# A change to a kernel

A Trainium2 kernel in raw Bass. Each change is traced through the code before it is run; then its result is given, and at the end why.

## The inputs

From the reference program:

~~~python
D_MODEL = 1024
BATCH = 1
SEQ = 1024
DEPTH = 2
GRID_W = 64
CTX_LEN = 256
N_MIXERS = 4
EPS = 1e-6
ROPE_THETA = 10000.0
BLOCK = 128
N_FOURIER_GROUPS = 4
FOURIER_GROUP = D_MODEL // N_FOURIER_GROUPS
CONV_WIDTH = 3
MLA_HEADS = 16
MLA_Q_RANK = 256
MLA_KV_RANK = 128
MLA_NOPE = 128
MLA_ROPE = 64
MLA_V = 128
MLA_SCALE = (MLA_NOPE + MLA_ROPE) ** -0.5
GQA_Q_HEADS = 16
GQA_KV_HEADS = 4
GQA_GROUP = GQA_Q_HEADS // GQA_KV_HEADS
GQA_HEAD_DIM = 64
GQA_SCALE = GQA_HEAD_DIM ** -0.5
WINDOW = 128
N_EXPERTS = 16
N_EXPERT_GROUPS = 4
EXPERTS_PER_GROUP = N_EXPERTS // N_EXPERT_GROUPS
TOP_K = 2
EXPERT_FF = 256
N_FOURIER_LAYERS = (DEPTH + 3) // N_MIXERS
N_CONV_LAYERS = (DEPTH + 2) // N_MIXERS
N_MLA_LAYERS = (DEPTH + 1) // N_MIXERS
N_GQA_LAYERS = DEPTH // N_MIXERS
kernel_name = "hybrid_interleaved_diffusion_backbone"
~~~

The reference program's inputs, by name, type and shape:

~~~text
x: float32 [1, 1024, 1024]
c: float32 [1, 1024]
ctx: float32 [1, 256, 1024]
c_ctx: float32 [1024]
w_ada: float32 [2, 1024, 6144]
b_ada: float32 [2, 6144]
norm_mix: float32 [2, 1024]
norm_ffn: float32 [2, 1024]
fourier_w_out: float32 [1, 1024, 1024]
conv_w_in: float32 [1, 1024, 3072]
conv_w: float32 [1, 3, 1024]
conv_w_out: float32 [1, 1024, 1024]
mla_w_in: float32 [0, 1024, 448]
mla_q_norm: float32 [0, 256]
mla_kv_norm: float32 [0, 128]
mla_w_uq: float32 [0, 256, 3072]
mla_w_ukv: float32 [0, 128, 4096]
mla_q_gain: float32 [0, 192]
mla_k_gain: float32 [0, 192]
mla_w_out: float32 [0, 2048, 1024]
gqa_w_in: float32 [0, 1024, 1536]
gqa_q_gain: float32 [0, 64]
gqa_k_gain: float32 [0, 64]
gqa_sink: float32 [0, 16]
gqa_w_out: float32 [0, 1024, 1024]
router_w: float32 [1024, 16]
router_bias: float32 [16]
moe_w_gate: float32 [2, 16, 1024, 256]
moe_w_up: float32 [2, 16, 1024, 256]
moe_w_down: float32 [2, 16, 256, 1024]
~~~

## The kernel

This version passes the check below. Parts that the changes do not touch are left out, as marked.

~~~python
import numpy as np
from contextlib import ExitStack
import concourse.bass as bass
from concourse import mybir
P = 128
SEQ, D = 1024, 1024
NT = SEQ // P
NC = D // P
BANK = 512
GROUPS, GROUP = 4, 256
EXPERTS, EGROUPS, PER_GROUP, TOP = 16, 4, 4, 2
FF = 256
PAIRS = SEQ * TOP
MAX_SLOTS = (PAIRS + EXPERTS * (P - 1)) // P
ADA = 6 * D
ADA_BLOCK = 256
N_ADA = ADA // ADA_BLOCK
EPS = 1e-6
TILES = [(1, 2), (257, 2), (513, 2), (769, 2), (2, 4), (514, 4), (4, 8), (0, 8)]
N_FOLD = 384
# ... lines 21 to 35 left out
C_IDENT, C_ONES, C_LOWER, C_ROW = 0, 128, 256, 384
# ... lines 37 to 52 left out
def backbone(nc, x, c, w_ada, b_ada, norm_mix, norm_ffn, fourier_w_out, conv_w_in, conv_w, conv_w_out,
# ... lines 54 to 58 left out
    def sem(name):
        return top.enter_context(nc.semaphore(name))
    def width(shape):
        n = 4
        for k in shape[1:]:
            n *= k
        return n
    class Region:
        def __init__(self, start):
            self.at = start
        def put(self, name, shape, dt=f32):
            t = nc.alloc_sbuf_tensor_at(name, shape, dt, offset=self.at)
            self.at += (width(shape) + 31) // 32 * 32
            return t
# ... lines 73 to 76 left out
    X = keep.put("X", [P, NT, D])
    XS = [keep.put(f"XS{i}", [P, D]) for i in range(2)]
    ROWS = keep.put("ROWS", [P, 4, D])
    G1, GS2, SH2, G2 = (ROWS[:, i, :] for i in range(4))
    K = keep.put("K", [P, N_CONST])
    ident, ones, lower = (K[:, a:a + P] for a in (C_IDENT, C_ONES, C_LOWER))
    RW = keep.put("RW", [P, NC, EXPERTS])
# ... lines 84 to 86 left out
    SC = keep.put("SC", [P, NC])
    NM = keep.put("NM", [P, 2, NC])
    AC = keep.put("AC", [P, 3, NC])
    SHS = keep.put("SHS", [P, 2, GROUPS])
    SS, VAR, SD, RS, RT = (keep.put(n, [P, NT]) for n in ("SS", "VAR", "SD", "RS", "RT"))
    TOKI = keep.put("TOKI", [P, MAX_SLOTS], u32)
    WOF = keep.put("WOF", [P, MAX_SLOTS])
# ... lines 94 to 96 left out
    ada_at = keep.at
    ACC = keep.put("ACC", [P, ADA])
    WA = [keep.put(f"WA{i}", [P, NC, ADA_BLOCK]) for i in range(2)]
    fourier_at = keep.at
    NF = keep.put("NF", [P, D])
    phase = keep.at
    PT = Region(base).put("PT", [P, NC, 2, N_FREQ])
    r = Region(base + width(PT.shape))
    FAB = r.put("FAB", [P, 2, D])
    FAA = r.put("FAA", [P, 2, D])
    r = Region(fourier_at)
    XN = r.put("XN", [P, NT, D])
    fold_at = r.at
    FB = r.put("FB", [P, 4, D])
    fa_at = r.at
    FA = r.put("FA", [P, 4, D])
    TB = r.put("TB", [P, N_TABLE])
    ef_at = r.at
    EF = [r.put(f"EF{i}", [P, 2, 2, N_FREQ]) for i in range(2)]
    assert r.at <= base + width(arena.shape) - 32, (r.at - base, width(arena.shape))
    r = Region(fa_at)
    FAAB = r.put("FAAB", [P, D])
    FAAA = r.put("FAAA", [P, D])
    WAE = Region(ef_at).put("WAE", [P, 2, NC, ADA_BLOCK])
    FT = Region(fourier_at).put("FT", [P, NC, SEQ])
    WF = Region(fold_at).put("WF", [P, NC, D])
    VS = Region(ada_at - width(SQ.shape)).put("VS", [P, 2, N_FOLD])
    r = Region(phase)
    WGU = [r.put(f"WGU{i}", [P, NC, 2 * FF]) for i in range(2)]
    WD = [r.put(f"WD{i}", [P, FF // P, D]) for i in range(2)]
    slots_at = r.at
    XG = [r.put(f"XG{i}", [P, D]) for i in range(2)]
    XT = [r.put(f"XT{i}", [P, NC, P]) for i in range(2)]
    YO = [r.put(f"YO{i}", [P, D]) for i in range(2)]
# ... lines 131 to 146 stand in the diff
    ZT = r.put("ZT", [P, NC, SEQ])
    WIN = [r.put(f"WIN{i}", [P, NC, 3, P]) for i in range(2)]
    CB = [r.put(f"CB{i}", [P, BANK]) for i in range(2)]
    U = r.put("U", [P, SEQ + 2])
    Z = Region(base + width(X.shape)).put("Z", [P, SEQ])
    assert r.at <= base + width(arena.shape) - 32, (r.at - base, width(arena.shape))
    BB = Region(base + width(X.shape) + width(Z.shape)).put("BB", [P, SEQ])
    XN2 = Region(zt_at).put("XN2", [P, NT, D])
    WOUT = Region(phase).put("WOUT", [P, NC, D])
    PS = top.enter_context(nc.psum_tensor("PS", [P, 8, BANK], f32))
    def bank(i, n=1):
        return PS[:, i:i + n, :].rearrange("p b n -> p (b n)")
    h_dram = [nc.dram_tensor(f"h_dram{i}", [SEQ, D], f32, kind="Internal").ap() for i in range(2)]
    y_dram = [nc.dram_tensor(f"y_dram{i}", [MAX_SLOTS * P, D], f32, kind="Internal").ap() for i in range(2)]
    consts_in, small_in, c_in, tables_in = sem("consts_in"), sem("small_in"), sem("c_in"), sem("tables_in")
    bias_in, norm_row_in, out_done = (
        sem(n) for n in ("bias_in", "norm_row_in", "out_done"))
    wf_in = [sem(f"wf_in{i}") for i in range(GROUPS)]
    wout_in = [sem(f"wout_in{i}") for i in range(4)]
    x_in = [sem(f"x_in{i}") for i in range(4)]
    res_in = [sem(f"res_in{i}") for i in range(NT)]
    wa_in = [sem(f"wa_in{i}") for i in range(4)]
    win_in = [sem(f"win_in{i}") for i in range(2)]
    h_stored = [sem(f"h_stored{i}") for i in range(4)]
    gathered = [[sem(f"gathered{layer}_{i}") for i in range(2)] for layer in range(2)]
# ... lines 172 to 178 stand in the diff
     gu_mm, silu_g, he_ready, he_tr, heT_ready, yd_mm, yo_ready, added, xn2_ready, conv_tr, hT_act,
     hT_dve, cin_mm, cb_ready, bb_ready, u_ready, z_ready, u_zero) = (
        sem(n) for n in ("pt_scaled rs_ready scaled acc_clear wa_used silu_c sq_done var_ready sd_ready folds cols_mm cols_ready step1_mm "
                         "pt_act pt_dve ef_ready step2_mm vs_ready ft_act ft_dve rows_mm row_evac y_mm x_ready "
                         "h_ready h_tr hT_ready router_mm logits_sig mask_ready rank_mm hot_ready table_mm routed "
                         "xt_tr xt_act xt_dve gu_mm silu_g he_ready he_tr heT_ready yd_mm yo_ready added "
                         "xn2_ready conv_tr hT_act hT_dve cin_mm cb_ready bb_ready u_ready z_ready u_zero").split())
# ... lines 186 to 191 stand in the diff
    WA_ALL = [WA[0][:], WA[1][:], WAE[:, 0], WAE[:, 1]]
    ALWAYS = PAIRS // P // 2
    SLOTS_OF = [(MAX_SLOTS + 1) // 2, MAX_SLOTS // 2]
    def ada_columns(layer, b):
# ... lines 196 to 201 left out
    def _(sp):
        sp.dma_start(K[:], constants).then_inc(consts_in, 16)
        xv = x_rows.rearrange("(t p) d -> p t d", p=P)
        for q in range(4):
            sp.dma_start(XN[:, q, :], xv[:, q, :]).then_inc(x_in[q], 16)
            sp.dma_start(XN[:, q + 4, :], xv[:, q + 4, :]).then_inc(x_in[q], 16)
        sp.dma_start(TB[:], tables).then_inc(tables_in, 16)
        for b in range(ADA_MIXER):
            if b >= 4:
                sp.wait_ge(wa_used, b - 3)
            load_ada(sp, 0, b, b % 4)
        for par in range(2):
            sp.wait_ge(wa_used, ADA_MIXER - 3 + par)
            load_ada(sp, 0, ADA_MIXER + par, par)
        with sp.Fori(ADA_MIXER // 2 + 1, N_ADA // 2) as i:
            for par in range(2):
                sp.wait_ge(wa_used, 2 * i + par - 1)
# ... lines 219 to 221 left out
        def load_gate_up(layer, e, par):
            for j, w in enumerate((moe_w_gate, moe_w_up)):
                src = w[layer].rearrange("e d f -> (e d) f")[ds(e * D, D), :].rearrange("(c p) f -> p c f", p=P)
                sp.dma_start(WGU[par][:, :, j * FF:(j + 1) * FF], src).then_inc(wgu_in[par], 16)
        def load_down(layer, e, par):
            src = moe_w_down[layer].rearrange("e f d -> (e f) d")[ds(e * FF, FF), :].rearrange("(f p) d -> p f d", p=P)
            sp.dma_start(WD[par][:], src).then_inc(wd_in[par], 16)
        def store_y(layer, s, par):
            sp.dma_start(y_dram[layer][ds(s * P, P), :], YO[par][:]).then_inc(y_stored[par], 16)
        def slot(layer, s, par, first=False, load2=True, load1=True):
# ... lines 232 to 244 left out
        for layer in range(2):
            for m in range(NT):
                sp.wait_ge(h_ready, layer * NT + m + 1)
                sp.dma_start(h_dram[layer][m * P:(m + 1) * P, :], H[m % 4][:]).then_inc(h_stored[m % 4], 16)
            sp.wait_ge(routed, layer + 1)
# ... lines 250 to 257 left out
            def skip_pair(i):
                sp.wait_ge(yo_ready, 2 * i + layer * MAX_SLOTS)
                for par in range(2):
# ... lines 261 to 265 left out
                    sp.wait_ge(y_stored[par], i * 16 + n * 16)
# ... lines 267 to 272 left out
            if layer == 0:
                with sp.Fori(0, ADA_MIXER // 2) as i:
                    for k in range(2):
                        slot(layer, 2 * i + (1 + k), 1 - k)
                        sp.wait_ge(wa_used, 2 * i + (N_ADA + k - 1))
# ... lines 278 to 286 left out
            with sp.Else():
                sp.wait_ge(wd_in[0], (PAIR_LOOPS + 1 + layer * SLOTS_OF[0]) * 16)
                sp.sem_inc(wd_in[0], 16)
                sp.wait_ge(yo_ready, 2 * PAIR_LOOPS + layer * MAX_SLOTS)
                for s in range(2 * PAIR_LOOPS, MAX_SLOTS):
                    sp.wait_ge(y_stored[s % 2], (s // 2 + layer * SLOTS_OF[s % 2]) * 16)
                    store_y(layer, s, s % 2)
            if layer == 0:
                def load_win(j, par):
                    src = conv_w_in[0].rearrange("(c p) (s n) -> p c s n", p=P, s=3)
                    for s in range(3):
                        sp.dma_start(WIN[par][:, :, s, :], src[:, :, s, ds(j * P, P)]).then_inc(win_in[par], 16)
                def load_ada_pair(j):
                    for k in range(2):
# ... lines 301 to 307 stand in the diff
                    for k in range(2):
                        sp.wait_ge(cin_mm, 4 * i + (2 * k - 2))
                        load_win(2 * i + k, k)
                        load_ada_pair(2 * i + (k - 1))
                load_ada_pair(NC - 1)
                sp.wait_ge(cin_mm, 2 * NC)
                for q in range(4):
                    sp.dma_start(WOUT[:, 2 * q:2 * q + 2, :],
                                 conv_w_out[0, 2 * q * P:2 * (q + 1) * P, :].rearrange("(j p) n -> p j n", p=P)
                                 ).then_inc(wout_in[q], 16)
        for m, (first, step) in enumerate(TILES):
            sp.wait_ge(added, 2 * NT + 2 * (m + 1))
            sp.dma_start(out_rows[ds(first, P, step=step), :], X[:, m, :]).then_inc(out_done, 16)
        sp.wait_ge(out_done, 16 * NT)
    @block.gpsimd
    def _(pool):
# ... lines 324 to 335 left out
        for layer in range(2):
# ... lines 337 to 341 left out
            pool.wait_ge(routed, layer + 1)
# ... lines 343 to 351 left out
                with pool.If(used > 2 * i):
                    for s in slots:
                        slot(layer, s, s % 2)
            for par in range(2):
# ... lines 356 to 366 stand in the diff
        def link(ins):
            count[0] += 1
            ins.then_inc(act_step, 1)
            act.wait_ge(act_step, count[0])
        with nc.allow_non_contiguous_dma(reason="vectors by channel, a few KB"):
            act.dma_start(CC[:], c[0].rearrange("(p k) -> p k", k=NC)).then_inc(c_in, 16)
            for i in range(2):
                act.dma_start(NM[:, i, :], norm_mix[i].rearrange("(k p) -> p k", p=P)).then_inc(small_in, 16)
            act.dma_start(RW[:], router_w.rearrange("(k p) e -> p k e", p=P)).then_inc(small_in, 16)
            act.dma_start(RB[:], router_bias.partition_broadcast(P)).then_inc(small_in, 16)
            for t in range(3):
# ... lines 378 to 395 stand in the diff
        def pt_evac(dt):
            act.wait_ge(step1_mm, dt + 1)
            nc.scalar.activation(PT[:, dt, :, 0:256], bank(dt % 2).rearrange("p (s n) -> p s n", s=2),
                                 ACT.Copy).then_inc(pt_act, 1)
# ... lines 400 to 427 left out
        for ch in range(4, NC):
            mix_evac(ch)
        act.wait_ge(ef_ready, GROUPS)
        for m, (first, step) in enumerate(TILES):
            act.dma_start(X[:, m, :], x_rows[ds(first, P, step=step), :]).then_inc(res_in[m], 16)
        def row_evac_act(n, row, b):
            act.wait_ge(rows_mm, n)
# ... lines 435 to 459 stand in the diff
                nc.scalar.activation(XT[par][:, 0:4, :].rearrange("p c n -> p (c n)"), bank(0),
                                     ACT.Copy).then_inc(xt_act, 1)
            def slot(s, par, more=True):
                b = layer * MAX_SLOTS
# ... lines 464 to 478 left out
            act.wait_ge(routed, layer + 1)
            used = slots_used(act)
            done = layer * MAX_SLOTS + 2
            with act.Fori(ALWAYS, PAIR_LOOPS) as i:
# ... lines 483 to 485 left out
                with act.Else():
                    act.wait_ge(xt_act, 2 * i + done)
# ... lines 488 to 490 left out
                slot(MAX_SLOTS - 2, 1)
                slot(MAX_SLOTS - 1, 0, more=False)
            with act.Else():
                act.wait_ge(xt_act, 2 * PAIR_LOOPS + done)
# ... lines 495 to 504 stand in the diff
                                         scale=AC[:, 1, ch:ch + 1], bias=AC[:, 0, ch:ch + 1]).then_inc(hT_act, 1)
                def cin_evac(q, half, first=False):
                    b = 3 * half
                    act.wait_ge(cin_mm, q + 1)
                    if not first:
                        act.wait_ge(u_ready, q - 1)
                    nc.scalar.activation(CB[half][:], bank(b), ACT.Copy).then_inc(cb_ready, 1)
                    if not first:
                        act.wait_ge(z_ready, j_of(q, half))
                    nc.scalar.activation(BB[:, half * BANK:(half + 1) * BANK], bank(b + 2),
# ... lines 515 to 524 left out
                row_evac_act(5, G1, 6)
                row_evac_act(6, SH2, 4)
                act.wait_ge(row_evac, 7)
                row_evac_act(8, G2, 4)
    @block.vector
    def _(dve):
        V = nc.vector
        count = [0]
        def link(ins):
# ... lines 534 to 550 stand in the diff
        V.tensor_tensor(FB[:], XN[:, 0:4, :], XN[:, 4:8, :], ALU.subtract).then_inc(folds, 1)
        link(V.tensor_tensor(FA[:], XN[:, 0:4, :], XN[:, 4:8, :], ALU.add))
        V.tensor_tensor(FAB[:], FA[:, 0:2, :], FA[:, 2:4, :], ALU.subtract).then_inc(folds, 1)
        link(V.tensor_tensor(FAA[:], FA[:, 0:2, :], FA[:, 2:4, :], ALU.add))
        dve.wait_ge(folds, 2)
        V.tensor_tensor(FAAB[:], FAA[:, 0, :], FAA[:, 1, :], ALU.subtract).then_inc(folds, 1)
        V.tensor_tensor(FAAA[:], FAA[:, 0, :], FAA[:, 1, :], ALU.add).then_inc(folds, 1)
        def ada_block(dst, par, loads, step_at):
            dve.wait_ge(wa_in[par], loads * 16)
            for k in range(NC):
                ins = V.scalar_tensor_tensor(out=dst, in0=WA_ALL[par][:, k, :], scalar=SC[:, k:k + 1], in1=dst,
                                             op0=ALU.mult, op1=ALU.add)
                if k < NC - 1:
                    ins.then_inc(dve_step, 1)
                    dve.wait_ge(dve_step, step_at + (k + 1))
            ins.then_inc(wa_used, 1)
        def ada_first(b):
            ada_block(ACC[:, b * ADA_BLOCK:(b + 1) * ADA_BLOCK], b % 2, (b - ADA_MIXER) // 2 + 1 + ADA_EARLY, count[0])
            count[0] += NC - 1
# ... lines 570 to 582 left out
        link(V.scalar_tensor_tensor(out=AC[:, 1, :], in0=bank(6)[:, NC:2 * NC], scalar=1.0, in1=NM[:, 0, :],
                                    op0=ALU.add, op1=ALU.mult))
# ... lines 585 to 589 left out
        V.tensor_scalar(SHS[:], SHS[:], at_zero, None, ALU.mult).then_inc(cols_ready, 1)
        dve.wait_ge(cols_ready, 1)
        def ef(g):
# ... lines 593 to 596 left out
            for i in range(2):
                ins = V.scalar_tensor_tensor(out=EF[g % 2][:, i], in0=b, scalar=AC[:, 1 + i, 2 * g + 1:2 * g + 2],
# ... lines 599 to 601 left out
            V.tensor_tensor(zero, zero, SHS[:, :, g], ALU.add).then_inc(ef_ready, 1)
        def mix_evac(ch):
# ... lines 604 to 609 left out
            V.tensor_tensor(FT[:, ch, 767:639:-1], u[:, 256:384], v[:, 256:384], ALU.add).then_inc(ft_dve, 1)
# ... lines 611 to 616 left out
        for ch in range(4, NC):
            mix_evac(ch)
        for b in range(4):
            ada_first(ADA_MIXER + b)
        def residual(n, m, b):
            dve.wait_ge(y_mm, n + 1)
            if n >= 2:
# ... lines 624 to 636 stand in the diff
            V.scalar_tensor_tensor(out=GS2, in0=bank(b, 2), scalar=1.0, in1=NF[:], op0=ALU.add,
# ... lines 638 to 655 stand in the diff
                return a.rearrange("p m (g e) -> p (m g) e", g=EGROUPS)
            def tiny(i, n):
                return TINY[:, i, 0:n]
            def over_e(a, n):
# ... lines 660 to 664 left out
            first, second, m1, m2 = t3(5), t3(6), t3(7), t3(8)
            link(V.tensor_tensor(biased, scores, RB[:, None, :].to_broadcast([P, NT, EXPERTS]), ALU.add))
            def first_of(dst, src, best, n, prio_b, shape):
                link(V.tensor_tensor(eq_of(n), src, best, ALU.is_equal))
# ... lines 669 to 688 left out
            link(V.tensor_tensor(g4(m1), g4(first), over_e(in_group, MG), ALU.mult))
            link(V.tensor_tensor(g4(m2), g4(second), over_e(in_group, MG), ALU.mult))
            both = t3(9)
            V.tensor_tensor(both, m1, m2, ALU.add).then_inc(mask_ready, 1)
            for i, mk in enumerate((m1, m2)):
                link(V.tensor_tensor(t3(10 + i), mk, scores, ALU.mult))
                link(V.tensor_reduce(tiny(8 + i, NT), t3(10 + i), X_AXIS, ALU.add))
            link(V.tensor_tensor(tiny(10, NT), tiny(8, NT), tiny(9, NT), ALU.add))
            link(V.reciprocal(tiny(11, NT), tiny(10, NT)))
            for i in range(TOP):
# ... lines 699 to 706 stand in the diff
            counts = tiny(12, EXPERTS)
            link(V.tensor_tensor(counts, before[:, NT - 1, :], total[:, NT - 1, :], ALU.add))
            over = t3(15).rearrange("p m e -> p (m e)").rearrange("p (e j) -> p e j", j=NT)
            link(V.tensor_tensor(over, counts[:, :, None].to_broadcast([P, EXPERTS, NT]),
                                 K[:, None, C_STEP:C_STEP + NT].to_broadcast([P, EXPERTS, NT]), ALU.is_gt))
            n_slots, start, end = tiny(13, EXPERTS), tiny(14, EXPERTS), tiny(15, EXPERTS)
            link(V.tensor_reduce(n_slots, over, X_AXIS, ALU.add))
            lower_e = SMALL[:, 16:18].rearrange("p a m e -> p (a m e)").rearrange("p (e k) -> p e k", k=EXPERTS)
            link(V.tensor_tensor(lower_e, n_slots[:, None, :].to_broadcast([P, EXPERTS, EXPERTS]),
                                 K[:, C_TRI:C_TRI + EXPERTS ** 2].rearrange("p (e k) -> p e k", k=EXPERTS), ALU.mult))
            link(V.tensor_reduce(start, lower_e, X_AXIS, ALU.add))
            link(V.tensor_tensor(end, start, n_slots, ALU.add))
            ended = SMALL[:, 18:23].rearrange("p a m e -> p (a m e)")[:, 0:MAX_SLOTS * EXPERTS].rearrange(
# ... lines 720 to 741 left out
            A = TOP * NT
            V.tensor_tensor(ROWHOT[:], row_f[:, :, None].to_broadcast([P, A, P]),
                            K[:, None, C_ROW:C_ROW + P].to_broadcast([P, A, P]), ALU.is_equal).then_inc(hot_ready, 1)
            link(V.tensor_tensor(SLOTHOT[:, :, 1, :], slot_f[:, :, None].to_broadcast([P, A, MAX_SLOTS]),
                                 K[:, None, C_SLOT:C_SLOT + MAX_SLOTS].to_broadcast([P, A, MAX_SLOTS]), ALU.is_equal))
            for i in range(TOP):
                V.tensor_tensor(SLOTHOT[:, i * NT:(i + 1) * NT, 0, :], SLOTHOT[:, i * NT:(i + 1) * NT, 1, :],
                                K[:, C_TOKEN:C_TOKEN + NT][:, :, None].to_broadcast([P, NT, MAX_SLOTS]),
                                ALU.mult).then_inc(hot_ready, 1)
            dve.wait_ge(hot_ready, 5 * layer + 3)
            for i in range(TOP):
                V.tensor_tensor(SLOTHOT[:, i * NT:(i + 1) * NT, 1, :], SLOTHOT[:, i * NT:(i + 1) * NT, 1, :],
# ... lines 754 to 761 stand in the diff
                V.tensor_copy(HET[par][:].rearrange("p f n -> p (f n)"), bank(3)[:, 0:FF]).then_inc(heT_ready, 1)
            def gated(s, par):
                dve.wait_ge(silu_g, s + (b + 1))
                V.tensor_tensor(HE[par][:], SG[:], bank(2)[:, FF:2 * FF], ALU.mult).then_inc(he_ready, 1)
# ... lines 766 to 768 left out
            def y_evac(s, par, stored, never_stored=False):
                dve.wait_ge(yd_mm, s + (b + 1))
                if not never_stored:
                    dve.wait_ge(y_stored[par], stored * 16 + layer * SLOTS_OF[par] * 16)
                V.scalar_tensor_tensor(out=YO[par][:], in0=bank(4, 2), scalar=WOF[:, ds(s, 1)], in1=G2,
                                       op0=ALU.mult, op1=ALU.mult).then_inc(yo_ready, 1)
# ... lines 775 to 828 left out
                dve.sem_inc(yo_ready, 3)
            if layer == 0:
                dve.wait_ge(cols_mm, 2)
                link(V.tensor_copy(AC[:, 0, :], bank(6)[:, 0:NC]))
# ... lines 833 to 848 stand in the diff
                    for at, (a, n, tok, step) in enumerate(((0, 2 * P, 2, 4), (2 * P, P, 4, 8), (3 * P, P, 0, 8))):
                        ins = V.tensor_scalar(HT[:, ch, tok:SEQ:step], src[:, a:a + n], AC[:, 1, ch:ch + 1],
                                              AC[:, 0, ch:ch + 1], ALU.mult, ALU.add)
                    ins.then_inc(hT_dve, 1)
# ... lines 853 to 856 left out
                with dve.Fori(0, NC) as j:
                    for half in range(2):
                        dve.wait_ge(cb_ready, 2 * j + (half + 1))
                        V.tensor_tensor(U[:, 1 + half * BANK:1 + (half + 1) * BANK], CB[half][:],
                                        bank(3 * half + 1), ALU.mult).then_inc(u_ready, 1)
                    dve.wait_ge(u_ready, 2 * j + 2)
                    at = j * per_block + count[0]
                    V.tensor_scalar(Z[:], U[:, 1:SEQ + 1], CW[:, 1, ds(j, 1)], None, ALU.mult).then_inc(dve_step, 1)
                    dve.wait_ge(dve_step, at + 1)
                    V.scalar_tensor_tensor(out=Z[:], in0=U[:, 0:SEQ], scalar=CW[:, 0, ds(j, 1)], in1=Z[:],
                                           op0=ALU.mult, op1=ALU.add).then_inc(dve_step, 1)
                    dve.wait_ge(dve_step, at + 2)
                    V.scalar_tensor_tensor(out=Z[:], in0=U[:, 2:SEQ + 2], scalar=CW[:, 2, ds(j, 1)], in1=Z[:],
                                           op0=ALU.mult, op1=ALU.add).then_inc(dve_step, 1)
                    dve.wait_ge(dve_step, at + 3)
                    dve.wait_ge(bb_ready, 2 * j + 2)
                    V.tensor_tensor(ZT[:, ds(j, 1), :].rearrange("p a n -> p (a n)"), Z[:], BB[:],
                                    ALU.mult).then_inc(z_ready, 1)
                    dve.wait_ge(z_ready, j + 1)
                    for k in range(2):
                        ada_block(ACC[:, ds((2 * j + (ADA_MIXER + k)) * ADA_BLOCK, ADA_BLOCK)], k,
                                  j + (ADA_LOADS + ADA_MIXER // 2 + 1), j * per_block + (3 + k * (NC - 1) + count[0]))
# ... lines 879 to 886 stand in the diff
        def columns():
            for j in range(2 * NC):
                ins = T.matmul(bank(6)[:, j:j + 1], ACC[:, j * P:(j + 1) * P], ones[:, 0:1], start=True, stop=True)
            ins.then_inc(cols_mm, 1)
        def row(piece, b):
            for h in range(2):
                ins = T.matmul(bank(b + h), ones, ACC[:, piece * D + h * BANK:piece * D + (h + 1) * BANK],
                               start=True, stop=True)
            ins.then_inc(rows_mm, 1)
        def step1(dt):
            if dt >= 2:
                pe.wait_ge(pt_act, 2 * dt - 3)
            cs = slice(dt * P, (dt + 1) * P)
# ... lines 900 to 912 left out
            T.matmul(bank(3)[:, 0:256], FAAA[:, cs], TB[:, 2816:3072], start=True, stop=True).then_inc(step1_mm, 1)
        def step2(g):
            pe.wait_ge(ef_ready, g + 1)
            for r in range(2):
# ... lines 917 to 924 left out
                for i in range(2):
                    at = N_FOLD + i * P
                    T.matmul(bank(b + i)[:, N_FOLD:BANK], cos, e[:, 0, at:at + P], start=True, stop=False)
                    T.matmul(bank(b + i)[:, N_FOLD:BANK], msin, e[:, 1, at:at + P], start=False, stop=True)
                T.matmul(bank(b + 1)[:, 0:N_FOLD], sin, e[:, 1, 0:N_FOLD], start=True, stop=True).then_inc(step2_mm, 1)
# ... lines 930 to 932 left out
            step1(dt)
        pe.wait_ge(wa_used, ADA_MIXER)
        columns()
        for g in range(GROUPS):
# ... lines 937 to 943 stand in the diff
            for ch in range(NC):
                if m == 0 and ch % 2 == 0:
                    pe.wait_ge(wf_in[ch // 2], 16)
                for h in range(2):
                    ins = T.matmul(bank(b + h), FT[:, ch, m * P:(m + 1) * P], WF[:, ch, h * BANK:(h + 1) * BANK],
                                   start=ch == 0, stop=ch == NC - 1)
            ins.then_inc(y_mm, 1)
# ... lines 951 to 991 stand in the diff
                pe.wait_ge(gathered[layer][par], nth * 16)
                for ch in range(NC):
                    ins = T.transpose(bank(0, 2)[:, ch * P:(ch + 1) * P], XG[par][:, ch * P:(ch + 1) * P], ident)
                ins.then_inc(xt_tr, 1)
            def gate_up(s, par, nth):
                pe.wait_ge(xt_act, s + (b0 + 1))
                pe.wait_ge(xt_dve, s + (b0 + 1))
                pe.wait_ge(wgu_in[par], nth * 32 + layer * SLOTS_OF[par] * 32)
                for ch in range(NC):
                    ins = T.matmul(bank(2), XT[par][:, ch, :], WGU[par][:, ch, :], start=ch == 0, stop=ch == NC - 1)
                ins.then_inc(gu_mm, 1)
            def hidden_transposes(s, par):
                for f in range(FF // P):
                    ins = T.transpose(bank(3)[:, f * P:(f + 1) * P], HE[par][:, f * P:(f + 1) * P], ident)
                ins.then_inc(he_tr, 1)
            def down(s, par, nth):
                pe.wait_ge(heT_ready, s + (b0 + 1))
                pe.wait_ge(wd_in[par], nth * 16 + layer * SLOTS_OF[par] * 16)
                for h in range(2):
                    for f in range(FF // P):
                        ins = T.matmul(bank(4 + h), HET[par][:, f, :], WD[par][:, f, h * BANK:(h + 1) * BANK],
                                       start=f == 0, stop=f == FF // P - 1)
                ins.then_inc(yd_mm, 1)
# ... lines 1015 to 1023 left out
            pe.wait_ge(routed, layer + 1)
# ... lines 1025 to 1056 left out
            if layer == 0:
                pe.wait_ge(wa_used, N_ADA + ADA_MIXER)
                columns()
                pe.wait_ge(xn2_ready, NT)
                for ch in range(NC):
# ... lines 1062 to 1064 left out
                    for m in range(NT):
                        ins = T.transpose(bank(2 * (ch % 2), 2)[:, m * P:(m + 1) * P],
                                          XN2[:, m, ch * P:(ch + 1) * P], ident)
                    ins.then_inc(conv_tr, 1)
                pe.wait_ge(hT_act, NC)
                pe.wait_ge(hT_dve, NC)
                def cin(j_plus, par, half, wait_free):
# ... lines 1072 to 1074 left out
                    for slot_b, s in enumerate((1, 2, 0)):
                        for ch in range(NC):
                            ins = T.matmul(bank(3 * half + slot_b), WIN[par][:, ch, s, :],
                                           HT[:, ch, half * BANK:(half + 1) * BANK], start=ch == 0, stop=ch == NC - 1)
                    ins.then_inc(cin_mm, 1)
# ... lines 1080 to 1088 left out
                pe.wait_ge(wa_used, 2 * N_ADA)
                row(2, 6)
                pe.wait_ge(bb_ready, 2 * NC)
                row(3, 4)
                pe.wait_ge(row_evac, 5)
                row(4, 6)
# ... lines 1095 to 1112 stand in the diff
def kernel(**inputs):
    import numpy as _np
    import concourse.bacc as _bacc
    from concourse import mybir as _mybir
# ... lines 1117 to 1120 left out
    for name, value in given:
        a = _np.ascontiguousarray(value)
        arrays[f"in_{name}_dram"] = a
        args.append(nc.dram_tensor(f"in_{name}_dram", a.shape, _mybir.dt.from_np(a.dtype), kind="ExternalInput").ap())
# ... lines 1125 to 1128 left out
~~~

## The check

Each version is built for the chip and then run in the instruction-level simulator with its race detector on. The run must end, and the outputs must be finite and agree with the reference within bounds. A version can fail by a data race, a semaphore race, a deadlock, NaN or inf, wrong values, a read of memory that it has not written, or a refusal by the build. The simulator fills memory that was never written with NaN and refuses most reads of bytes that still belong to an earlier tile. The race detector takes semaphore waits and drains, with what follows from them, as order. Queue order serves between TensorE's matmuls and transposes, except in the row-tile case below; on another engine it does not order a compute instruction's write after an earlier compute instruction's read, whatever the distance. It also counts as data races, when nothing orders them, two engines on one PSUM bank and 32-partition quadrant, reads included; two matmuls from different row tiles of one tiling mode into one bank and quadrant; and two Pool instructions in which different Q7 cores both read or both write the same 16 partitions, the cores being counted from each operand's start partition. A wait on an engine's compute instruction covers its earlier compute instructions. Most reads of SBUF or PSUM bytes last written under another tensor's name are refused, padding included.

## Change 1, to the kernel above

~~~diff
--- before.py
+++ after.py
@@ -131,16 +131,16 @@
     HE = [r.put(f"HE{i}", [P, FF]) for i in range(2)]
     HET = [r.put(f"HET{i}", [P, FF // P, P]) for i in range(2)]
     SG = r.put("SG", [P, FF])
-    r = Region(slots_at)
+    r = Region(phase + 2 * width(FT.shape))
     H = [r.put(f"H{i}", [P, D]) for i in range(4)]
     HTM = [r.put(f"HTM{i}", [P, NC, P]) for i in range(2)]
-    ROWHOT = r.put("ROWHOT", [P, TOP * NT, P])
-    SLOTHOT = r.put("SLOTHOT", [P, TOP * NT, 2, MAX_SLOTS])
     r = Region(phase)
     SMALL = r.put("SMALL", [P, 24, NT, EXPERTS])
     TINY = r.put("TINY", [P, 24, 40])
+    ROWHOT = r.put("ROWHOT", [P, TOP * NT, P])
+    SLOTHOT = r.put("SLOTHOT", [P, TOP * NT, 2, MAX_SLOTS])
     assert r.at <= base + width(arena.shape) - 32, (r.at - base, width(arena.shape))
-    CG = [Region(phase + 4096 * i).put(f"CG{i}", [P, D]) for i in range(4)]
+    CG = [Region(phase + 4096 * i).put(f"CG{i}", [P, D]) for i in range(8)]
     r = Region(phase)
     HT = r.put("HT", [P, NC, SEQ])
     zt_at = r.at
@@ -172,7 +172,7 @@
     wgu_in = [sem(f"wgu_in{i}") for i in range(2)]
     wd_in = [sem(f"wd_in{i}") for i in range(2)]
     y_stored = [sem(f"y_stored{i}") for i in range(2)]
-    cg_in = [sem(f"cg_in{i}") for i in range(4)]
+    cg_in = [sem(f"cg_in{i}") for i in range(8)]
     (pt_scaled, rs_ready, scaled, acc_clear, wa_used, silu_c, sq_done, var_ready, sd_ready, folds, cols_mm, cols_ready, step1_mm, pt_act,
      pt_dve, ef_ready, step2_mm, vs_ready, ft_act, ft_dve, rows_mm, row_evac, y_mm, x_ready, h_ready, h_tr,
      hT_ready, router_mm, logits_sig, mask_ready, rank_mm, hot_ready, table_mm, routed, xt_tr, xt_act, xt_dve,
@@ -186,6 +186,7 @@
     act_step, dve_step = sem("act_step"), sem("dve_step")
     block = top.enter_context(nc.Block())
     PAIR_LOOPS = (MAX_SLOTS - 3) // 2
+    NORMS = ((0, 1, 2, 3), (4, 5), (6,), (7,))
     ADA_MIXER = 2 * D // ADA_BLOCK
     ADA_EARLY = ADA_MIXER // 4
     ADA_LOADS = ADA_EARLY + (N_ADA - ADA_MIXER) // 2
@@ -301,7 +302,8 @@
                         sp.wait_ge(wa_used, 2 * j + (N_ADA + ADA_MIXER + k - 1))
                         load_ada(sp, 1, 2 * j + (ADA_MIXER + k), k)
                 load_ada_pair(0)
-                sp.wait_ge(added, 2 * NT)
+                for par in range(2):
+                    sp.wait_ge(y_stored[par], 16 * SLOTS_OF[par])
                 load_win(0, 0)
                 load_win(1, 1)
                 with sp.Fori(1, NC // 2) as i:
@@ -356,11 +358,11 @@
                 pool.wait_ge(y_stored[par], 16 * SLOTS_OF[par] * (layer + 1))
             for q in range(TOP * NT):
                 n = layer * TOP * NT + q
-                if q >= 4:
-                    pool.wait_ge(added, n - 3)
-                pool.indirect_dma_start(out=CG[q % 4][:], out_offset=None, in_=y_dram[layer],
+                if q >= 8:
+                    pool.wait_ge(added, n - 7)
+                pool.indirect_dma_start(out=CG[q % 8][:], out_offset=None, in_=y_dram[layer],
                                         in_offset=bass.IndirectOffsetOnAxis(ap=POSI[:, q % 2, q // 2:q // 2 + 1], axis=0)
-                                        ).then_inc(cg_in[q % 4], 16)
+                                        ).then_inc(cg_in[q % 8], 16)
     @block.scalar
     def _(act):
         count = [0]
@@ -378,18 +380,21 @@
                 act.dma_start(CW[:, t, :], conv_w[0, t].rearrange("(k p) -> p k", p=P)).then_inc(small_in, 16)
         act.wait_ge(c_in, 16)
         nc.scalar.activation(SC[:], CC[:], ACT.Silu).then_inc(silu_c, 1)
-        def squares(src, m, done):
-            count[0] += 1
+        norms = {"squares": 0, "roots": 0}
+        def squares(src, m):
+            norms["squares"] += 1
             nc.scalar.activation(SQ[:], src, ACT.Square, accum_out=SS[:, m:m + 1]).then_inc(sq_done, 1)
-            act.wait_ge(sq_done, done)
-        def root(n):
-            act.wait_ge(var_ready, n + 1)
-            nc.scalar.activation(SD[:], VAR[:], ACT.Sqrt).then_inc(sd_ready, 1)
+            act.wait_ge(sq_done, norms["squares"])
+        def root(tiles=range(NT)):
+            cols = slice(tiles[0], tiles[-1] + 1)
+            norms["roots"] += 1
+            act.wait_ge(var_ready, norms["roots"])
+            nc.scalar.activation(SD[:, cols], VAR[:, cols], ACT.Sqrt).then_inc(sd_ready, 1)
         for q in range(4):
             act.wait_ge(x_in[q], 32)
-            squares(XN[:, q, :], q, 2 * q + 1)
-            squares(XN[:, q + 4, :], q + 4, 2 * q + 2)
-        root(0)
+            squares(XN[:, q, :], q)
+            squares(XN[:, q + 4, :], q + 4)
+        root()
         act.wait_ge(rs_ready, 1)
         for t in (6, 3, 7):
             nc.scalar.activation(XN[:, t, :], XN[:, t, :], ACT.Copy, scale=RS[:, t:t + 1]).then_inc(scaled, 1)
@@ -435,25 +440,40 @@
             nc.scalar.activation(row, bank(b, 2), ACT.Copy).then_inc(row_evac, 1)
         row_evac_act(1, G1, 6)
         for layer in range(2):
-            for m in range(NT):
+            def square_of(m):
                 act.wait_ge(x_ready, layer * NT + m + 1)
-                squares(X[:, m, :], m, NT * (1 + 2 * layer) + m + 1)
-            root(1 + 2 * layer)
-            if layer == 0:
-                act.dma_start(NF[:], norm_ffn[0].partition_broadcast(P)).then_inc(norm_row_in, 16)
-                row_evac_act(2, SH2, 4)
-                act.wait_ge(row_evac, 3)
-                row_evac_act(4, G2, 4)
-                act.wait_ge(row_evac, 4)
-                act.dma_start(NF[:], norm_ffn[1].partition_broadcast(P)).then_inc(norm_row_in, 16)
-            for m in range(NT):
+                squares(X[:, m, :], m)
+            def transposed(m):
                 act.wait_ge(h_tr, layer * NT + m + 1)
                 if m >= 2:
                     act.wait_ge(router_mm, layer * NT + m - 1)
-                nc.scalar.activation(HTM[m % 2][:].rearrange("p c n -> p (c n)"), bank(2 * (m % 2), 2),
+                nc.scalar.activation(HTM[m % 2][:].rearrange("p c n -> p (c n)"), bank(4, 2),
                                      ACT.Copy).then_inc(hT_ready, 1)
+            for m in range(4):
+                square_of(m)
+            root(NORMS[0])
+            if layer == 0:
+                act.dma_start(NF[:], norm_ffn[0].partition_broadcast(P)).then_inc(norm_row_in, 16)
+                row_evac_act(2, SH2, 4)
+            square_of(4)
+            if layer == 0:
+                act.wait_ge(row_evac, 3)
+                row_evac_act(4, G2, 4)
+                act.dma_start(NF[:], norm_ffn[1].partition_broadcast(P)).then_inc(norm_row_in, 16)
+            square_of(5)
+            root(NORMS[1])
+            transposed(0)
+            transposed(1)
+            square_of(6)
+            for m in range(2, 6):
+                transposed(m)
+            root(NORMS[2])
+            transposed(6)
+            square_of(7)
+            root(NORMS[3])
+            transposed(7)
             act.wait_ge(router_mm, (layer + 1) * NT)
-            nc.scalar.activation(SMALL[:, 0].rearrange("p m e -> p (m e)"), bank(4)[:, 0:P],
+            nc.scalar.activation(SMALL[:, 0].rearrange("p m e -> p (m e)"), bank(6)[:, 0:P],
                                  ACT.Sigmoid).then_inc(logits_sig, 1)
             def xt_evac(s, par):
                 act.wait_ge(xt_tr, s + (layer * MAX_SLOTS + 1))
@@ -495,10 +515,11 @@
                 act.sem_inc(silu_g, 2)
                 act.sem_inc(xt_act, 1)
             if layer == 0:
-                for m in range(NT):
-                    act.wait_ge(added, 2 * (m + 1))
-                    squares(X[:, m, :], m, 2 * NT + m + 1)
-                root(2)
+                for tiles in NORMS:
+                    for m in tiles:
+                        act.wait_ge(added, 2 * (m + 1))
+                        squares(X[:, m, :], m)
+                    root(tiles)
                 for ch in range(NC):
                     act.wait_ge(conv_tr, ch + 1)
                     nc.scalar.activation(HT[:, ch, 1:SEQ:2], bank(2 * (ch % 2)), ACT.Identity,
@@ -534,17 +555,22 @@
             count[0] += 1
             ins.then_inc(dve_step, 1)
             dve.wait_ge(dve_step, count[0])
-        def rstd(n):
-            dve.wait_ge(sq_done, NT * (n + 1))
-            V.tensor_scalar(VAR[:], SS[:], 1.0 / D, EPS, ALU.mult, ALU.add).then_inc(var_ready, 1)
-            dve.wait_ge(sd_ready, n + 1)
-            link(V.reciprocal(RS[:], SD[:]))
-            link(V.tensor_tensor(RT[:], RS[:], RS[:], ALU.mult))
-            link(V.tensor_tensor(RT[:], RT[:], VAR[:], ALU.mult))
-            link(V.tensor_scalar(RT[:], RT[:], -0.5, 1.5, ALU.mult, ALU.add))
-            V.tensor_tensor(RS[:], RS[:], RT[:], ALU.mult).then_inc(rs_ready, 1)
-            dve.wait_ge(rs_ready, n + 1)
-        rstd(0)
+        norms = {"squares": 0, "roots": 0}
+        def rstd(tiles=range(NT)):
+            cols = slice(tiles[0], tiles[-1] + 1)
+            var, rs, rt = VAR[:, cols], RS[:, cols], RT[:, cols]
+            norms["squares"] += len(tiles)
+            norms["roots"] += 1
+            dve.wait_ge(sq_done, norms["squares"])
+            V.tensor_scalar(var, SS[:, cols], 1.0 / D, EPS, ALU.mult, ALU.add).then_inc(var_ready, 1)
+            dve.wait_ge(sd_ready, norms["roots"])
+            link(V.reciprocal(rs, SD[:, cols]))
+            link(V.tensor_tensor(rt, rs, rs, ALU.mult))
+            link(V.tensor_tensor(rt, rt, var, ALU.mult))
+            link(V.tensor_scalar(rt, rt, -0.5, 1.5, ALU.mult, ALU.add))
+            V.tensor_tensor(rs, rs, rt, ALU.mult).then_inc(rs_ready, 1)
+            dve.wait_ge(rs_ready, norms["roots"])
+        rstd()
         for t in (0, 4, 1, 5, 2):
             V.tensor_scalar(XN[:, t, :], XN[:, t, :], RS[:, t:t + 1], None, ALU.mult).then_inc(scaled, 1)
         dve.wait_ge(scaled, NT)
@@ -624,13 +650,6 @@
                 dve.wait_ge(x_ready, n - 1)
             link(V.tensor_tensor(XS[m % 2][:], bank(b, 2), G1, ALU.mult))
             V.tensor_tensor(X[:, m, :], X[:, m, :], XS[m % 2][:], ALU.add).then_inc(x_ready, 1)
-        dve.wait_ge(row_evac, 1)
-        for m in range(NT):
-            dve.wait_ge(res_in[m], 16)
-            residual(m, m, 2 * (m % 2))
-            if m < 6:
-                for b in range(2):
-                    ada_first(ADA_MIXER + 4 + 2 * m + b)
         def scale_row(layer, n, b):
             dve.wait_ge(norm_row_in, 16 * (layer + 1))
             dve.wait_ge(rows_mm, n)
@@ -638,18 +657,41 @@
                                    op1=ALU.mult).then_inc(row_evac, 1)
         for layer in range(2):
             n0 = layer * NT
-            rstd(1 + 2 * layer)
-            if layer == 0:
-                dve.wait_ge(row_evac, 2)
-                scale_row(0, 3, 6)
-            dve.wait_ge(row_evac, 4 * (layer + 1))
-            for m in range(NT):
+            def branch_added(m):
+                if layer == 0:
+                    if m == 0:
+                        dve.wait_ge(row_evac, 1)
+                    dve.wait_ge(res_in[m], 16)
+                residual(n0 + m, m, 2 * (m % 2))
+                if layer == 0 and m < 4:
+                    for b in range(3):
+                        ada_first(ADA_MIXER + 4 + 3 * m + b)
+            def hidden(m):
                 if m >= 4:
                     dve.wait_ge(h_stored[m % 4], 16 * (2 * layer + 1))
                     dve.wait_ge(h_tr, n0 + m - 3)
                 link(V.scalar_tensor_tensor(out=H[m % 4][:], in0=X[:, m, :], scalar=RS[:, m:m + 1], in1=GS2,
                                             op0=ALU.mult, op1=ALU.mult))
                 V.tensor_tensor(H[m % 4][:], H[m % 4][:], SH2, ALU.add).then_inc(h_ready, 1)
+            for m in range(5):
+                branch_added(m)
+            if layer == 0:
+                dve.wait_ge(row_evac, 2)
+                scale_row(0, 3, 6)
+            branch_added(5)
+            rstd(NORMS[0])
+            dve.wait_ge(row_evac, 4 * layer + 3)
+            for m in range(4):
+                hidden(m)
+            branch_added(6)
+            rstd(NORMS[1])
+            hidden(4)
+            hidden(5)
+            rstd(NORMS[2])
+            hidden(6)
+            branch_added(7)
+            rstd(NORMS[3])
+            hidden(7)
             def t3(i):
                 return SMALL[:, i]
             def g4(a):
@@ -699,8 +741,8 @@
                 link(V.tensor_tensor(tiny(8 + i, NT), tiny(8 + i, NT), tiny(11, NT), ALU.mult))
             dve.wait_ge(rank_mm, layer + 1)
             posn, total, before = t3(12), t3(13), t3(14)
-            link(V.tensor_copy(posn.rearrange("p m e -> p (m e)"), bank(5)[:, 0:P]))
-            link(V.tensor_copy(total.rearrange("p m e -> p (m e)"), bank(5)[:, P:2 * P]))
+            link(V.tensor_copy(posn.rearrange("p m e -> p (m e)"), bank(7)[:, 0:P]))
+            link(V.tensor_copy(total.rearrange("p m e -> p (m e)"), bank(7)[:, P:2 * P]))
             link(V.memset(before[:, 0, :], 0.0))
             for m in range(1, NT):
                 link(V.tensor_tensor(before[:, m, :], before[:, m - 1, :], total[:, m - 1, :], ALU.add))
@@ -754,8 +796,8 @@
                                 tiny(8 + i, NT)[:, :, None].to_broadcast([P, NT, MAX_SLOTS]),
                                 ALU.mult).then_inc(hot_ready, 1)
             dve.wait_ge(table_mm, layer + 1)
-            link(V.tensor_copy(TOKI[:], bank(6)[:, 0:MAX_SLOTS]))
-            V.tensor_copy(WOF[:], bank(6)[:, MAX_SLOTS:2 * MAX_SLOTS]).then_inc(routed, 1)
+            link(V.tensor_copy(TOKI[:], bank(5)[:, 0:MAX_SLOTS]))
+            V.tensor_copy(WOF[:], bank(5)[:, MAX_SLOTS:2 * MAX_SLOTS]).then_inc(routed, 1)
             b = layer * MAX_SLOTS
             def heT_evac(s, par):
                 dve.wait_ge(he_tr, s + (b + 1))
@@ -833,16 +875,18 @@
                 V.scalar_tensor_tensor(out=AC[:, 1, :], in0=bank(6)[:, NC:2 * NC], scalar=1.0, in1=NM[:, 1, :],
                                        op0=ALU.add, op1=ALU.mult).then_inc(cols_ready, 1)
                 dve.wait_ge(cols_ready, 2)
-            for q in range(TOP * NT):
-                n = layer * TOP * NT + q
-                dve.wait_ge(cg_in[q % 4], 16 * (4 * layer + q // 4 + 1))
-                if q % 2:
-                    dve.wait_ge(added, n)
-                V.tensor_tensor(X[:, q // 2, :], X[:, q // 2, :], CG[q % 4][:], ALU.add).then_inc(added, 1)
-            if layer == 0:
-                rstd(2)
-                for m in range(NT):
-                    V.tensor_scalar(XN2[:, m, :], X[:, m, :], RS[:, m:m + 1], None, ALU.mult).then_inc(xn2_ready, 1)
+            for tiles in NORMS:
+                for q in range(2 * tiles[0], 2 * tiles[-1] + 2):
+                    n = layer * TOP * NT + q
+                    dve.wait_ge(cg_in[q % 8], 16 * (2 * layer + q // 8 + 1))
+                    if q % 2:
+                        dve.wait_ge(added, n)
+                    V.tensor_tensor(X[:, q // 2, :], X[:, q // 2, :], CG[q % 8][:], ALU.add).then_inc(added, 1)
+                if layer == 0:
+                    rstd(tiles)
+                    for m in tiles:
+                        V.tensor_scalar(XN2[:, m, :], X[:, m, :], RS[:, m:m + 1], None, ALU.mult).then_inc(xn2_ready, 1)
+            if layer == 0:
                 for ch in range(NC):
                     dve.wait_ge(conv_tr, ch + 1)
                     src = bank(2 * (ch % 2) + 1)
@@ -879,8 +923,6 @@
                 count[0] += per_block * NC
                 dve.wait_ge(row_evac, 6)
                 scale_row(1, 7, 6)
-                for m in range(NT):
-                    residual(NT + m, m, 2 * (m % 2))
     @block.tensor
     def _(pe):
         T = nc.tensor
@@ -937,7 +979,7 @@
             step2(g)
         pe.wait_ge(ft_dve, NC)
         pe.wait_ge(ft_act, NC)
-        for m in range(NT):
+        def fourier_out(m):
             b = 2 * (m % 2)
             if m >= 2:
                 pe.wait_ge(x_ready, m - 1)
@@ -951,41 +993,64 @@
             if m == 0:
                 pe.wait_ge(wa_used, ADA_MIXER + D // ADA_BLOCK)
                 row(2, 6)
-        pe.wait_ge(wa_used, N_ADA)
-        row(3, 4)
-        pe.wait_ge(row_evac, 1)
-        row(4, 6)
-        pe.wait_ge(row_evac, 2)
-        row(5, 4)
+            if m == 4:
+                pe.wait_ge(wa_used, N_ADA)
+                row(3, 4)
+                pe.wait_ge(row_evac, 1)
+                row(4, 6)
+            if m == 5:
+                pe.wait_ge(row_evac, 2)
+                row(5, 4)
+        def conv_out(m):
+            b = 2 * (m % 2)
+            if m >= 2:
+                pe.wait_ge(x_ready, NT + m - 1)
+            first, step = TILES[m]
+            last = first + (P - 1) * step + 1
+            for ch in range(NC):
+                if m == 0 and ch % 2 == 0:
+                    pe.wait_ge(wout_in[ch // 2], 16)
+                for h in range(2):
+                    ins = T.matmul(bank(b + h), ZT[:, ch, first:last:step], WOUT[:, ch, h * BANK:(h + 1) * BANK],
+                                   start=ch == 0, stop=ch == NC - 1)
+            ins.then_inc(y_mm, 1)
         for layer in range(2):
             n0, b0 = layer * NT, layer * MAX_SLOTS
-            if layer == 0:
-                pe.wait_ge(row_evac, 4)
-            pe.wait_ge(x_ready, n0 + NT)
+            mixer_out = conv_out if layer else fourier_out
             def router(m):
                 pe.wait_ge(hT_ready, n0 + m + 1)
                 for ch in range(NC):
-                    ins = T.matmul(bank(4)[:, m * EXPERTS:(m + 1) * EXPERTS], HTM[m % 2][:, ch, :], RW[:, ch, :],
+                    ins = T.matmul(bank(6)[:, m * EXPERTS:(m + 1) * EXPERTS], HTM[m % 2][:, ch, :], RW[:, ch, :],
                                    start=ch == 0, stop=ch == NC - 1)
                 ins.then_inc(router_mm, 1)
-            for m in range(NT):
+            def hidden_transposed(m):
+                if m == 0:
+                    pe.wait_ge(row_evac, 4 * (layer + 1))
+                else:
+                    pe.wait_ge(hT_ready, n0 + m)
                 pe.wait_ge(h_ready, n0 + m + 1)
-                if m >= 2:
-                    pe.wait_ge(hT_ready, n0 + m - 1)
                 for ch in range(NC):
-                    ins = T.transpose(bank(2 * (m % 2), 2)[:, ch * P:(ch + 1) * P], H[m % 4][:, ch * P:(ch + 1) * P],
-                                      ident)
+                    ins = T.transpose(bank(4, 2)[:, ch * P:(ch + 1) * P], H[m % 4][:, ch * P:(ch + 1) * P], ident)
                 ins.then_inc(h_tr, 1)
-                if m >= 1:
-                    router(m - 1)
-            router(NT - 1)
+            for m in range(NT - 1):
+                mixer_out(m)
+            hidden_transposed(0)
+            for m in range(5):
+                hidden_transposed(m + 1)
+                router(m)
+            mixer_out(NT - 1)
+            router(5)
+            hidden_transposed(6)
+            router(6)
+            hidden_transposed(7)
+            router(7)
             both = SMALL[:, 9].rearrange("p m e -> p (m e)")
             pe.wait_ge(mask_ready, layer + 1)
-            T.matmul(bank(5)[:, 0:P], lower, both, start=True, stop=True)
-            T.matmul(bank(5)[:, P:2 * P], ones, both, start=True, stop=True).then_inc(rank_mm, 1)
+            T.matmul(bank(7)[:, 0:P], lower, both, start=True, stop=True)
+            T.matmul(bank(7)[:, P:2 * P], ones, both, start=True, stop=True).then_inc(rank_mm, 1)
             pe.wait_ge(hot_ready, 5 * (layer + 1))
             for a in range(TOP * NT):
-                ins = T.matmul(bank(6)[:, 0:2 * MAX_SLOTS], ROWHOT[:, a, :], SLOTHOT[:, a].rearrange("p k s -> p (k s)"),
+                ins = T.matmul(bank(5)[:, 0:2 * MAX_SLOTS], ROWHOT[:, a, :], SLOTHOT[:, a].rearrange("p k s -> p (k s)"),
                                start=a == 0, stop=a == TOP * NT - 1)
             ins.then_inc(table_mm, 1)
             def transposes(s, par, nth):
@@ -1095,18 +1160,6 @@
                 pe.wait_ge(row_evac, 6)
                 row(5, 4)
                 pe.wait_ge(z_ready, NC)
-                for m, (first, step) in enumerate(TILES):
-                    b = 2 * (m % 2)
-                    if m >= 2:
-                        pe.wait_ge(x_ready, NT + m - 1)
-                    last = first + (P - 1) * step + 1
-                    for ch in range(NC):
-                        if m == 0 and ch % 2 == 0:
-                            pe.wait_ge(wout_in[ch // 2], 16)
-                        for h in range(2):
-                            ins = T.matmul(bank(b + h), ZT[:, ch, first:last:step], WOUT[:, ch, h * BANK:(h + 1) * BANK],
-                                           start=ch == 0, stop=ch == NC - 1)
-                    ins.then_inc(y_mm, 1)
     top.close()
 INPUTS = ["x", "c", "w_ada", "b_ada", "norm_mix", "norm_ffn", "fourier_w_out", "conv_w_in", "conv_w", "conv_w_out",
           "router_w", "router_bias", "moe_w_gate", "moe_w_up", "moe_w_down"]
~~~

### Trace

1. The diff, hunk by hunk.
- Layout: `H`/`HTM` move to `phase + 2 * width(FT.shape)`; `ROWHOT`/`SLOTHOT` follow `TINY`; `CG` grows to 8 buffers.
- `cg_in` grows to 8 semaphores; `NORMS` splits the tiles 4/2/1/1.
- SP: the wait on `added` before `load_win` becomes waits on `y_stored`.
- Pool: the `CG` ring has depth 8.
- ACT: `squares` and `root` keep their own counts; squares, roots and `HTM` copies are interleaved; banks 4-5 hold the transposes and bank 6 the logits; the `NF` loads and row copies come after partial norms.
- DVE: `rstd(tiles)`; residuals are split into `branch_added`, `hidden` is interleaved; rank is read in bank 7, the table in bank 5; the `added` loop goes by `NORMS`; the conv residual loop is removed from the tail of layer 0.
- PE: `fourier_out`/`conv_out` interleave with transposes and router; the rows are issued inside `fourier_out(4)` and `(5)`.

2. Layout in bytes. `FT` is 8·1024·4 = 32768 wide, so `H` starts at phase+65536, takes 16384, and `HTM` 8192 more, ending at phase+90112. `WIN`, `CB` and `U` start at the same phase+65536 (`HT` and `ZT` take 65536) and end at phase+65536+24576+4096+4104 = phase+98312, which the unchanged assert already covers. `WF` ends at fourier_at+65536 = phase+61440, below `H`. `MAX_SLOTS` is (2048+2032)//128 = 31; `SMALL` 12288 + `TINY` 3840 + `ROWHOT` 8192 + `SLOTHOT` 3968 = 28288. Space is not an issue.

3. Norm counts. Old `rstd(0)` waited `sq_done` 8 and `sd_ready` 1; the new `rstd()` adds 8 squares and 1 root, giving the same. ACT's `root()` waits `var_ready` 1. Both sides then advance one root per `NORMS` entry: the first `root(NORMS[0])` in layer 0 waits `var_ready` 2, and `rstd(NORMS[0])` waits `sq_done` 12 and `sd_ready` 2. The two counters agree.

4. The ada blocks. `ADA_MIXER` is 8 and `N_ADA` is 24. Blocks 8-11 come from the four earlier `ada_first` calls. `branch_added(m)` for m = 0..3 calls `ada_first(12 + 3m + b)` with b = 0..2, hence blocks 12-14, 15-17, 18-20, 21-23. The last is 23, so `wa_used` reaches 24 after `branch_added(3)`. The last comes before `branch_added(4)`, so PE's `pe.wait_ge(wa_used, N_ADA)` in `fourier_out(4)` can be met before DVE needs `y_mm` 5, and `y_mm` 5 is incremented by the matmuls before that wait. No cycle there.

5. Layer 0 on PE, first trips. `fourier_out(0)` gives `y_mm` 1 and then `row(2, 6)` gives the first row of this phase. ACT's `row_evac_act(1, G1, 6)` copies it and gives `row_evac` 1. DVE's `branch_added(0)` waits `row_evac` 1 and `res_in[0]`, then the residual gives `x_ready` 1. `fourier_out(2)` waits `x_ready` 1, and so on. `fourier_out(4)` waits `x_ready` 3, gives `y_mm` 5, then `row(3, 4)` (`rows_mm` 2), then `row_evac` 1 is already met and `row(4, 6)` gives `rows_mm` 3. Bank 4 was last read by the mixer evacuations, covered by `pe.wait_ge(ft_dve, NC)` and `ft_act`. Fine up to here.

6. DVE in layer 0. It runs `branch_added(0..4)` and reaches `x_ready` 5. The next lines are `dve.wait_ge(row_evac, 2)` and `scale_row(0, 3, 6)`, whose first line is `dve.wait_ge(norm_row_in, 16 * (layer + 1))`. Only after those come `branch_added(5)` and `rstd(NORMS[0])`. Question: who brings `row_evac` to 2 and `norm_row_in` to 16?

7. ACT in layer 0. It runs `square_of(0..3)`, needing `x_ready` 1..4, all available. Then `root(NORMS[0])` executes `act.wait_ge(var_ready, norms["roots"])` with `norms["roots"]` = 2. Only afterwards does it issue `act.dma_start(NF[:], norm_ffn[0]...)`, which increments `norm_row_in`, and `row_evac_act(2, SH2, 4)`, which gives `row_evac` 2.

8. Sources of `var_ready`. The printed increment is the `tensor_scalar` at the head of `rstd`. The first call `rstd()` gave 1. The second comes from `rstd(NORMS[0])`, which stands behind DVE's two waits. The old numbering, `root(1)` waiting 2 and matched by `rstd(1)`, confirms that exactly one increment precedes this point, unseen lines included.

9. Sources of `row_evac`. Increment 1 is G1. Increment 2 is the SH2 copy on ACT behind the root; increment 3 is DVE's own `scale_row`, behind the wait; increment 4 is the G2 copy, later on ACT. The old waits (`row_evac` 1, 2, 3, 4 in this order) match these four. Nothing else can supply the second.
The cycle is therefore: DVE waits `row_evac` 2 → ACT waits `var_ready` 2 → DVE's `rstd(NORMS[0])`, later in DVE's own stream. Each engine has one instruction stream, so neither passes its wait. In the old order `rstd(1 + 2 * layer)` stood before `dve.wait_ge(row_evac, 2)`, which kept it open.

10. Could another engine free it? PE finishes `fourier_out(4)`; `fourier_out(5)` waits `x_ready` 4, runs, gives `y_mm` 6, then blocks in `pe.wait_ge(row_evac, 2)`. SP waits for `h_ready` 1, Pool for `routed` 1. All engines stand still.

11. The remaining places, briefly. `NF` lies at `fourier_at`, exactly where `FT[:, 0, :]` lies. The `NF` load is now issued after only six `y_mm`, while `fourier_out(6)` and `(7)` still read `FT[:, ch, ...]` with ch = 0. Nothing orders those reads before the DMA, and `fourier_out(7)` comes after transposes that need `NF` data. That is a second fault, a race or a read of bytes under another name, but the load is never issued because ACT stays before it.

12. Pool and DVE on `CG`: q = 8 waits `added` n−7, the add of q−8; `cg_in[q % 8]` at layer 0 expects 16·(q//8+1), at layer 1 16·(2+q//8+1). Two uses per layer per buffer, consistent. `branch_added` in layer 1 covers the removed residual loop with `residual(8 + m, m, ...)`. Not reached either.

13. Was any fault met before the stop? The executed prefix adds only the earlier `row(3, 4)`/`row(4, 6)` and the interleaved squares. Row 4 into bank 6 waits `row_evac` 1, which covers the G1 copy; squares write `SS` columns after the `rstd()` that read them, behind `x_ready`. No earlier fault shows.

14. Weighing: the NF/FT overlap is real but lies behind the block. The cycle between DVE's `dve.wait_ge(row_evac, 2)` and ACT's `var_ready` 2 holds on every schedule, in layer 0. The forecast is a deadlock.

Verdict before the run: it deadlocks (chance of passing: 2 in 100).

### Result

The version deadlocked.

~~~text
DeadlockException: Deadlock detected!
simulate(): machine quiescent with 42 timeline(s) still parked — deadlock:
  core 0 I-1349: parked on SemWait { wait: SyncWait { sync_type: semaphore, id: 175, ant_name: Some("rows_mm"), wait_mode: sem_ge_imm, wait_value: Some(4), wait_reg: None }, receive_overhead_ns: 35 }
  core 0 I-190: parked on SemWait { wait: SyncWait { sync_type: semaphore, id: 179, ant_name: Some("h_ready"), wait_mode: sem_ge_imm, wait_value: Some(1), wait_reg: None }, receive_overhead_ns: 0 }
  core 0 I-1926: parked on SemWait { wait: SyncWait { sync_type: semaphore, id: 162, ant_name: Some("var_ready"), wait_mode: sem_ge_imm, wait_value: Some(2), wait_reg: None }, receive_overhead_ns: 8 }
  core 0 I-2854: parked on SemWait { wait: SyncWait { sync_type: semaphore, id: 176, ant_name: Some("row_evac"), wait_mode: sem_ge_imm, wait_value: Some(2), wait_reg: None }, receive_overhead_ns: 11 }
  core 0 I-4452: parked on SemWait { wait: SyncWait { sync_type: semaphore, id: 176, ant_name: Some("row_evac"), wait_mode: sem_ge_imm, wait_value: Some(2), wait_reg: None }, receive_overhead_ns: 29 }
[cut]
~~~

## Trying a fix

Steps 6 to 9 found it: I-1926 (`var_ready` 2) is ACT, and the `row_evac` 2 waits include DVE. `row_evac_act(2, SH2, 4)` must precede `root(NORMS[0])`. The NF/FT overlap of step 11 then needs separate bytes for row 0 and a later row 1 load.

~~~diff
--- before.py
+++ after.py
@@ -119,4 +119,5 @@
     FAAA = r.put("FAAA", [P, D])
     WAE = Region(ef_at).put("WAE", [P, 2, NC, ADA_BLOCK])
+    NF0 = Region(fa_at + width(FA.shape)).put("NF0", [P, D])
     FT = Region(fourier_at).put("FT", [P, NC, SEQ])
     WF = Region(fold_at).put("WF", [P, NC, D])
@@ -452,13 +453,12 @@
             for m in range(4):
                 square_of(m)
+            if layer == 0:
+                act.dma_start(NF0[:], norm_ffn[0].partition_broadcast(P)).then_inc(norm_row_in, 16)
+                row_evac_act(2, SH2, 4)
             root(NORMS[0])
-            if layer == 0:
-                act.dma_start(NF[:], norm_ffn[0].partition_broadcast(P)).then_inc(norm_row_in, 16)
-                row_evac_act(2, SH2, 4)
             square_of(4)
             if layer == 0:
                 act.wait_ge(row_evac, 3)
                 row_evac_act(4, G2, 4)
-                act.dma_start(NF[:], norm_ffn[1].partition_broadcast(P)).then_inc(norm_row_in, 16)
             square_of(5)
             root(NORMS[1])
@@ -471,4 +471,6 @@
             transposed(6)
             square_of(7)
+            if layer == 0:
+                act.dma_start(NF[:], norm_ffn[1].partition_broadcast(P)).then_inc(norm_row_in, 16)
             root(NORMS[3])
             transposed(7)
@@ -654,5 +656,5 @@
             dve.wait_ge(norm_row_in, 16 * (layer + 1))
             dve.wait_ge(rows_mm, n)
-            V.scalar_tensor_tensor(out=GS2, in0=bank(b, 2), scalar=1.0, in1=NF[:], op0=ALU.add,
+            V.scalar_tensor_tensor(out=GS2, in0=bank(b, 2), scalar=1.0, in1=(NF if layer else NF0)[:], op0=ALU.add,
                                    op1=ALU.mult).then_inc(row_evac, 1)
         for layer in range(2):
~~~

ACT now needs only `rows_mm` 2 for the SH2 copy, so DVE reaches `rstd(NORMS[0])`. `NF0` takes 4096 bytes of the dead `TB`, between `WF` and `H`; `NF` is filled after `x_ready` 8, past the last `FT` read. The main risk lies in left-out slot code: `CG` now also covers `WGU[1]`, and an unconsumed prefetch there would race. The printed counts otherwise close, so a pass is likely. Chance of passing: 77 in 100.

The patched version passed the check.

The run confirms that the wait cycle is gone; the patched version was not run on a chip. The patch cures the fault and keeps the interleaving. The first split root now follows the SH2 copy, and the second norm load waits for `square_of(7)`. The try's "must precede" is too strong: DVE's `rstd(NORMS[0])` could instead go before `dve.wait_ge(row_evac, 2)`, which also breaks the cycle. That was not run, and the `NF`/`FT` overlap would still have to be removed. No run had the new order without the `NF0` hunks, so the runs do not show what the check says of the overlap; that fault rests on the code. The prefetch risk in the forecast was a guess at left-out lines.

## Why change 1 failed

The rule comes from the code and the message: each of these streams stands at its wait, and the increment it needs lies behind another's.

In the old kernel `rstd(1 + 2 * layer)` stood before `dve.wait_ge(row_evac, 2)`. A chip would hang too (not run): the debugging page of the Trainium skill names unsatisfiable semaphore waits as a cause of hangs.

The trace in hindsight. The forecast was right. Step 9 decided it, with steps 7 and 8.
Step 10, "Pool for `routed` 1", is likely false. SP, ACT, DVE and PE account for the other four waits, so the `rows_mm` 4 wait (I-1349) likely is Pool's, in left-out lines; it is starved by the same cycle.
Step 13, "adds only the earlier `row(3, 4)`/`row(4, 6)` and the interleaved squares", is false: the prefix also runs three `ada_first` blocks per tile for tiles 0 to 3, where two ran before.
Step 5's bank 4 readers rest on left-out lines.
Step 11's `NF`/`FT` overlap was never reached; the patched version removes it with `NF0` and the later `NF` load.

To carry over. When work is reordered or interleaved across engines, list for each engine the waits and increments in issue order, and check that no wait needs an increment that, directly or through other engines' waits, can come only after that wait has passed.
